# A change to a kernel

A Trainium2 kernel in raw Bass. Each change is traced through the code before it is run; then its result is given, and at the end why.

## The inputs

From the reference program:

~~~python
D_MODEL = 1024
BATCH = 1
SEQ = 512
DEPTH = 2
CTX_LEN = 256
GRID_W = 64
MIX_W = D_MODEL
FOURIER_W = MIX_W // 4
FOURIER_GROUPS = 4
FOURIER_GD = FOURIER_W // FOURIER_GROUPS
POOL_W = MIX_W // 4
POOL_WINDOWS = (2, 4, 8, 16)
POOL_GD = POOL_W // len(POOL_WINDOWS)
ATTN_W = MIX_W - FOURIER_W - POOL_W
QK_DIM = 64
V_DIM = 2 * QK_DIM
N_HEADS = ATTN_W // V_DIM
QK_W = N_HEADS * 2 * QK_DIM
Q_BLOCK = 128
ROPE_THETA = 10000.0
EPS = 1e-6
A_OFF = 0
B_OFF = A_OFF + FOURIER_W
Q_OFF = B_OFF + POOL_W
K_OFF = Q_OFF + QK_W
V_OFF = K_OFF + QK_W
G_OFF = V_OFF + ATTN_W
IN_W = G_OFF + MIX_W
HEAD_DIM = 128
RET_HEADS = D_MODEL // (2 * HEAD_DIM)
RET_DK = HEAD_DIM
RET_DV = HEAD_DIM
HGRN_HEADS = D_MODEL // (2 * HEAD_DIM)
HGRN_DK = HEAD_DIM
HGRN_DV = HEAD_DIM
RET_WIDTH = RET_HEADS * RET_DV
HGRN_WIDTH = HGRN_HEADS * HGRN_DV
MIX_WIDTH = RET_WIDTH + HGRN_WIDTH
RET_QK_W = RET_HEADS * RET_DK
HGRN_QK_W = HGRN_HEADS * HGRN_DK
IN_COLS = sum(SPLIT_SIZES)
D_FF = 2816
def setup_inputs(seed=0):
    out = dict(first_inputs(seed))
    for name, value in second_inputs(seed + 1).items():
        if name != "x":
            out[name + "_2"] = value
    return out
def setup_inputs(seed=0):
    import zlib
    import numpy as np
    out = dict(_drawn_inputs(seed))
    spreads = {}
    factors = {'norm_g': 3.99,
     'qk_norm_g': 8.0,
     'lam_vecs': 4.487,
     'subln_g': 7.383,
     'ret_norm_w_2': 26.189,
     'hgrn_norm_w_2': 27.146,
     'hgrn_lb_logits_2': 8.0,
     'norm1_w_2': 6.784,
     'norm2_w_2': 7.677,
     'ada_b_2': 3.791,
     'conv_b_2': 47.022,
     'final_norm_w_2': 7.33}
    for name, (base, spread) in spreads.items():
        noise = np.random.default_rng([zlib.crc32(name.encode()), seed]).standard_normal(out[name].shape)
        drawn = base * np.exp(spread * noise) if base else spread * noise
        out[name] = jnp.asarray(drawn.astype(out[name].dtype))
    for name, factor in factors.items():
        out[name] = (out[name] * factor).astype(out[name].dtype)
    return out
~~~

## The kernel

This version passes the check below. Parts that the changes do not touch are left out, as marked.

~~~python
import math
from collections import namedtuple
import numpy as np
import concourse.bass as bass
from concourse import mybir
F32 = mybir.dt.float32
F32R = mybir.dt.float32r
BF16 = mybir.dt.bfloat16
I32 = mybir.dt.int32
ALU = mybir.AluOpType
ACT = mybir.ActivationFunctionType
AX = mybir.AxisListType.X
# ... lines 13 to 26 left out
MOD_COLS = 512
# ... lines 28 to 43 left out
    at, places = 0, {}
# ... lines 45 to 49 left out
def lay_out(inputs):
# ... lines 51 to 59 left out
    for which, name in enumerate(("w_pool", "w_fourier")):
# ... lines 61 to 127 left out
SIGNALS = """
# ... lines 129 to 134 left out
    mod_landed0 mod_landed1 mod_done
# ... lines 136 to 156 left out
Tile = namedtuple("Tile", "stage n k ring source pair parts evac")
Chunk = namedtuple("Chunk", "place buffer landed free done source conditions outs")
# ... lines 159 to 164 left out
class Kernel:
    def __init__(self, nc, dram):
        self.nc, self.dram = nc, dram
        self.sem = Signals(*(nc.alloc_semaphore(name) for name in SIGNALS))
# ... lines 169 to 181 left out
    def place(self, name, shape, dt=F32, at=None):
# ... lines 183 to 204 left out
    def place_first(self):
# ... lines 206 to 233 left out
        self.start_rows = [self.place(f"start_mod_rows{m}", [P, D], at=at) for m, at in enumerate(places)]
# ... lines 235 to 247 left out
        self.mod_places = [self.place_mods("in", room + 16 * 3072, 1, self.conditions),
# ... lines 249 to 256 left out
    def place_second(self):
# ... lines 258 to 284 left out
        self.mixed = [self.place(f"mixed_{n}", [P, KT, TX], F32R, at=base + 16384 * j) for j, n in enumerate(("hi", "lo"))]
# ... lines 286 to 297 left out
        for tag, at in (("mixer", gates), ("ffn", gates + 16384)):
            self.mod_places.append(self.place_mods(tag, at + 4096, 2, self.place(f"conditions_{tag}", [P, 1, D], at=at)))
# ... lines 300 to 304 left out
    def modulation(self, l, first, n=1):
# ... lines 306 to 310 left out
    def weight_tile(self, name, l, n, first=0, k=KT):
        return self.dram[name][l].rearrange("(k p) n -> p k n", p=P)[:, first:first + k, n * P:(n + 1) * P]
    def plan_tiles(self):
        self.tiles, self.stage_tiles, s = [], {}, self.sem
# ... lines 315 to 318 left out
        def add(stage, n, k, ring, source, pair, parts, evac):
            self.stage_tiles.setdefault(stage, []).append(len(self.tiles))
            self.tiles.append(Tile(stage, n, k, ring, source, pair, parts, evac))
        heads = [tile + r for r in range(HEADS) for tile in (TILE_K, TILE_Q, TILE_V)]
        for l in (0, 1):
# ... lines 324 to 330 left out
            for n in range(8):
                parts = [((1 if l else 2) * (n % 2) + p, *cut) for p, cut in enumerate(LENGTHS[l])]
                add(("out", l), n, KT, 0, self.weight_tile("w_out", l, n), mixed, parts, "v")
        for l in (0, 1):
            heads = [tile + r for r in range(HEADS) for tile in (RQ, RK, RV)]
            for i, n in enumerate((*range(HF, HI), *range(HQ, HF), *range(HI, HG), *heads, *range(RG, HQ), *range(HG, 32))):
# ... lines 337 to 339 left out
            for half in (0, 1):
                for i in range(FFH):
                    for j, name in enumerate(("w_gate_2", "w_val_2")):
# ... lines 343 to 347 left out
        self.part_done, self.part_read, self.bank_free, self.evacuated = [], [], [], []
        for u, t in enumerate(self.tiles):
            done, read, free = [], [], []
            for p, (bank, _, _) in enumerate(t.parts):
# ... lines 352 to 358 left out
                free.append(occupant.get(bank))
                occupant[bank] = read[-1]
            for table, entry in ((self.part_done, done), (self.part_read, read), (self.bank_free, free)):
                table.append(entry)
            self.evacuated.append(read[-1])
        self.buffers, self.landed, self.load_after, self.round_after, self.split_after = [], [], [], [], []
        self.split, splits, at = [], [0, 0], {}
# ... lines 366 to 372 left out
        loads, inside, free = [[0, 0, 0], [0, 0, 0]], {}, []
        for u, t in enumerate(self.tiles):
# ... lines 375 to 382 left out
            else:
                if not free:
                    free = [self.last_tile(("in", 1))] * 6
# ... lines 386 to 389 left out
                before = max(free[c] for c in cells)
# ... lines 391 to 394 left out
                for c in cells:
                    free[c] = u
            loads[t.ring][slot] += 16
            self.landed.append((self.weight_landed[t.ring][slot], loads[t.ring][slot]))
    def narrow_slot(self, stage, i):
        first, skips = {"in2": (0, (10, 20)), "out2": (1, ()), "ffn": (0, (20, 21))}[stage[0]]
# ... lines 401 to 404 left out
    def plan_chunks(self):
        self.chunks, self.chunks_done = {}, {}
        done, turns, landed, last = 0, {}, [0, 0], {}
        def beside(stage, i, place, source, conditions, outs):
            nonlocal done
            turn = turns[place] = turns.get(place, -1) + 1
            buffer = turn % len(self.mod_places[place][1])
            landed[buffer] += 16
            self.chunks.setdefault((stage, i), []).append(Chunk(place, buffer, (self.mod_landed[buffer], landed[buffer]),
                                                                last.get(buffer, 0), done, source, conditions, outs))
            done += len(outs)
            last[buffer] = self.chunks_done[stage] = done
# ... lines 417 to 430 left out
        for j, (l, c) in enumerate(early):
            i = len(beside_in[0])
            first(*((("in", 0), beside_in[0][j]) if j < i else (("out", 0), j - i + 1)), l, c, (0, 1))
        for j, i in enumerate(beside_in[1]):
# ... lines 435 to 452 left out
def load_tile(k, u):
    t, sync = k.tiles[u], k.nc.sync
    if k.load_after[u]:
        sync.wait_ge(*k.load_after[u])
    sync.dma_start(k.buffers[u][0].rearrange("p (k n) -> p k n", k=t.k), t.source).then_inc(k.landed[u][0], 16)
def round_tile(k, u):
    raw, hi, _ = k.buffers[u]
    k.nc.scalar.wait_ge(*k.landed[u])
# ... lines 461 to 467 left out
    k.nc.gpsimd.wait_ge(k.sem.weight_rounded, u + 1)
    if k.split_after[u]:
        k.nc.gpsimd.wait_ge(*k.split_after[u])
    k.nc.gpsimd.tensor_tensor(lo, raw, hi.bitcast(F32), ALU.subtract).then_inc(k.sem.weight_split, 1)
def split_tile_vector(k, u):
    if k.split[u][0] is not k.sem.weight_split_v:
        return
    raw, hi, lo = k.buffers[u]
    k.nc.vector.wait_ge(k.sem.weight_rounded, u + 1)
    if k.split_after[u]:
        k.nc.vector.wait_ge(*k.split_after[u])
    k.nc.vector.tensor_tensor(lo, raw, hi.bitcast(F32), ALU.subtract).then_inc(k.sem.weight_split_v, 1)
def multiply_rows(k, u, p, rows, ready=None, after=None, spent=None):
    t, tensor = k.tiles[u], k.nc.tensor
    _, hi, lo = k.buffers[u]
    bank, first, count = t.parts[p]
    if rows[0] == 0:
        tensor.wait_ge(*k.split[u])
        if k.bank_free[u][p]:
            tensor.wait_ge(*k.bank_free[u][p])
    for q in rows:
        if ready:
            ready(q)
        cut = slice(q * P, (q + 1) * P)
        for n, (w, x) in enumerate(((hi, t.pair[0]), (hi, t.pair[1]), (lo, t.pair[0]))):
            last = tensor.matmul(k.ps[:, bank, 0:count], w[:, cut], x[q][:, first:first + count],
                                 start=(q == 0 and n == 0), stop=(q == t.k - 1 and n == 2))
        if q == t.k - 1:
            last.then_inc(k.part_done[u][p][0], 1)
        elif spent:
            last.then_inc(spent, 1)
        if after:
            after(q)
def multiply_part(k, u, p, ready=None, after=None):
    t, tensor = k.tiles[u], k.nc.tensor
    _, hi, lo = k.buffers[u]
    bank, first, count = t.parts[p]
    tensor.wait_ge(k.sem.weight_rounded, u + 1)
    if k.bank_free[u][p]:
        tensor.wait_ge(*k.bank_free[u][p])
    n = 0
    for w, x in ((hi, t.pair), (lo, t.pair[:1])):
        if w is lo:
            tensor.wait_ge(*k.split[u])
        for q in range(t.k):
            if ready and w is hi:
                ready(q)
            for rows in x:
                n += 1
                last = tensor.matmul(k.ps[:, bank, 0:count], w[:, q * P:(q + 1) * P], rows[q][:, first:first + count],
                                     start=(n == 1), stop=(n == 3 * t.k))
                if n == 3 * t.k:
                    last.then_inc(k.part_done[u][p][0], 1)
                if after and n % 3 == 0:
                    after(n // 3 - 1)
def multiply_tile(k, u, ready=None, after=None):
    for p in range(len(k.tiles[u].parts)):
        multiply_part(k, u, p, ready, after)
def multiply_staggered(k, u, lags, ready):
    for step in range(KT + lags[-1]):
        for n, lag in enumerate(lags):
            if 0 <= step - lag < KT:
# ... lines 530 to 539 stand in the diff
EARLIER_LOWS = 35
EARLY_LAGS = {3: (0, 3, 5), 4: (0, 6, 8), 5: (0, 3, 5)}
EARLY_SUMS, EARLY_SPREAD = {3: 3, 4: 5, 5: 3}, {3: 4, 4: 6, 5: 4}
BIAS_ROWS = (5, 6, 7)
def early(call):
    return KT * EARLY_CALLS.index(call), 3 * EARLY_CALLS.index(call)
def early_stage(call):
    return (("ffn", 0, 0), ("in2", 1), ("ffn", 1, 0))[EARLY_CALLS.index(call)]
def early_segment(k, call):
    return second_norm_segments(k, call // 5 if call != 4 else 1, 0 if call == 4 else 1)[0][2:]
def early_tensor(k, call):
    s, tensor, own = k.sem, k.nc.tensor, k.stage_tiles[early_stage(call)]
    rows, biases = early(call)
    def ready(q):
        tensor.wait_ge(s.early_low, rows + q + 1)
    lags = EARLY_LAGS[call]
    for step in range(KT + lags[-1]):
        for n, lag in enumerate(lags):
            if 0 <= step - lag < KT:
                multiply_rows(k, own[n], 0, (step - lag,), ready, None, s.early_spent if n == 2 else None)
        if step == EARLY_SUMS[call]:
            tensor.wait_ge(s.early_summed, rows + KT)
            for q in range(4):
                last = tensor.matmul(k.ps[:, 2, q:q + 1], k.ssq[:, q * P:(q + 1) * P], k.ones[:, 0:1], start=True, stop=True)
            last.then_inc(s.norm_summed, 1)
        if step == EARLY_SPREAD[call]:
            tensor.wait_ge(s.norm_inverted, norms_before(call) + 1)
            for q in range(4):
                over = k.roots[:, q:q + 1].broadcast_to([P, P])
                last = tensor.transpose(spread_roots(k, TX)[:, q * P:(q + 1) * P], over, k.ident)
            last.then_inc(s.norm_spread, 1)
    tensor.wait_ge(s.bias_reduced, biases + 3)
    for n in range(3):
        last = tensor.matmul(k.ps[:, 2, 4 + n:5 + n], k.bias_sums[:, n, :], k.ones[:, 0:1], start=True, stop=True)
    last.then_inc(s.bias_summed, 1)
def early_ready(k, call):
    def ready(q):
        k.nc.tensor.wait_ge(k.sem.h_low_v, EARLIER_LOWS + early(call)[0] + q + 1)
    return ready
def early_row_scalar(k, call, stage, n):
    s, scalar, (rows, _), (gain, _) = k.sem, k.nc.scalar, early(call), early_segment(k, call)
    x = k.xT[:, n, X_]
    scalar.wait_ge(*k.evacuated[k.stage_tiles[stage][n]])
    if n >= 2:
        scalar.wait_ge(s.early_summed, rows + n - 1)
    scalar.activation(k.early_squares[n % 2][:, :], x, ACT.Square).then_inc(s.early_squared, 1)
    scalar.activation(k.h2[0][:, n, :], x, ACT.Copy, scale=gain[:, n:n + 1]).then_inc(s.early_high, 1)
def early_add_vector(k, call, n):
    s, vector, rows = k.sem, k.nc.vector, early(call)[0]
    vector.wait_ge(s.early_squared, rows + n + 1)
    if n:
        vector.wait_ge(s.early_summed, rows + n)
    vector.tensor_tensor(k.ssq[:, X_], k.ssq[:, X_], k.early_squares[n % 2][:, :], ALU.add).then_inc(s.early_summed, 1)
def early_low_vector(k, call, n):
    s, vector, rows, (gain, _) = k.sem, k.nc.vector, early(call)[0], early_segment(k, call)
    vector.wait_ge(s.early_high, rows + n + 1)
    vector.scalar_tensor_tensor(k.h2[1][:, n, :], k.xT[:, n, X_], gain[:, n:n + 1], k.h2[0][:, n, :].bitcast(F32), ALU.mult,
                                ALU.subtract).then_inc(s.early_low, 1)
def bias_scalar(k, call, n):
    s, scalar, u, (_, shift) = k.sem, k.nc.scalar, k.stage_tiles[early_stage(call)][n], early_segment(k, call)
    at = early(call)[1] + n
    scalar.wait_ge(*k.landed[u])
# ... lines 602 to 616 left out
    own = k.stage_tiles[early_stage(call)]
# ... lines 618 to 623 left out
        bias_scalar(k, call, 2)
    for q in range(KT):
        if q in (5, 7):
            round_tile(k, own[3 + (q == 7)])
        if q == 5 and call != 4:
            scalar.wait_ge(s.weight_used, own[0] + 1)
            scalar_load_condition(k, 3, 0, 2)
        scalar.wait_ge(s.normed, rows_before(call) + q + 1)
        if q == KT - 1:
            scalar.wait_ge(s.weight_used, own[2] + 1)
        else:
            scalar.wait_ge(s.early_spent, (KT - 1) * rows // KT + q + 1)
        scalar.activation(k.h2[0][:, q, :], k.norm_tmp2[q % 3][:, :], ACT.Identity, bias=shift[:, q:q + 1]).then_inc(
            s.h_high, 1)
    scalar.activation(k.ssq[:, X_], spread_roots(k, TX), ACT.Copy).then_inc(s.early_moved, 1)
    scalar.wait_ge(s.bias_summed, biases // 3 + 1)
    scalar.activation(k.early_bias, k.ps[:, 2, 4:7], ACT.Copy).then_inc(s.bias_ready, 1)
    round_tile(k, own[5])
def early_norm_vector(k, call):
    s, vector, (rows, biases), (gain, shift) = k.sem, k.nc.vector, early(call), early_segment(k, call)
    own = k.stage_tiles[early_stage(call)]
    split_tile_vector(k, own[1])
    early_add_vector(k, call, KT - 1)
    early_low_vector(k, call, KT - 1)
    split_tile_vector(k, own[2])
    if call != 4:
        bias_vector(k, call, 2)
    norm_invert(k, call, TX)
    vector.wait_ge(s.norm_spread, norms_before(call) + 1)
    for turn in range(KT + 2):
        if turn < KT:
            if turn >= 3:
                vector.wait_ge(s.h_low_v, EARLIER_LOWS + rows + turn - 2)
            vector.scalar_tensor_tensor(k.norm_tmp2[turn % 3][:, :], k.xT[:, turn, X_], gain[:, turn:turn + 1],
                                        spread_roots(k, TX), ALU.mult, ALU.mult).then_inc(s.normed, 1)
        if call == 4 and turn in (2, 4):
            bias_vector(k, call, turn // 2)
        if turn >= 2:
            q = turn - 2
            vector.wait_ge(s.normed, rows_before(call) + q + 1)
            vector.wait_ge(s.h_high, rows_before(call) + q + 1)
            vector.scalar_tensor_tensor(k.h2[1][:, q, :], k.norm_tmp2[q % 3][:, :], shift[:, q:q + 1],
                                        k.h2[0][:, q, :].bitcast(F32), ALU.add, ALU.subtract).then_inc(s.h_low_v, 1)
    split_tile_vector(k, own[3])
    vector.wait_ge(s.early_moved, biases // 3 + 1)
    for n in range(3):
        if n:
            split_tile_vector(k, own[3 + n])
        product = k.ps[:, k.tiles[own[n]].parts[0][0], :]
        vector.wait_ge(s.weight_used, own[n] + 1)
        vector.tensor_tensor(product, product, k.ssq[:, X_], ALU.mult).then_inc(s.early_scaled, 1)
def finish_early(k, call, n):
    s, scalar, biases = k.sem, k.nc.scalar, early(call)[1]
    product = k.ps[:, k.tiles[k.stage_tiles[early_stage(call)][n]].parts[0][0], :]
    scalar.wait_ge(s.bias_ready, biases // 3 + 1)
    scalar.wait_ge(s.early_scaled, biases + n + 1)
    settle_scalar(k, scalar.activation(product, product, ACT.Identity, bias=k.early_bias[:, n:n + 1]))
def linear_gpsimd(k, stage, then, first=0):
    own = k.stage_tiles[stage]
    for i, u in enumerate(own):
        if first and i == 0:
# ... lines 685 to 693 stand in the diff
        early_tensor(k, call)
    for i, u in enumerate(own):
        if i >= first:
            multiply_tile(k, u, ready if i == first else None)
def linear_scalar(k, stage, then, evacuate=None, conditions=None, first=0, call=None):
    own = k.stage_tiles[stage]
    for i, u in enumerate(own):
        if i >= first and (u != own[-1] or then):
            round_tile(k, u + 1)
        if call is not None:
            if i:
                early_row_scalar(k, call, stage, i - 1)
            if i in BIAS_ROWS and (call != 4 or i == BIAS_ROWS[0]):
                bias_scalar(k, call, BIAS_ROWS.index(i))
        if conditions and i == 3:
            silu_conditions(k, *conditions, (0,))
        if evacuate:
            evacuate(u)
def linear_vector(k, stage, evacuate=None, last=None, first=0, call=None):
    own = k.stage_tiles[stage]
    for i, u in enumerate(own):
        if last and u == own[-1]:
            last()
        if i >= first and u + 1 < len(k.tiles):
            split_tile_vector(k, u + 1)
        if call is not None:
            if i:
                early_add_vector(k, call, i - 1)
                early_low_vector(k, call, i - 1)
            if i == BIAS_ROWS[1] or i > BIAS_ROWS[1] and call != 4:
                bias_vector(k, call, BIAS_ROWS.index(i) - 1)
        if evacuate:
            evacuate(u)
        sum_chunks(k, stage, i)
# ... lines 728 to 735 stand in the diff
def sum_chunk(k, c):
    vector, (conditions, w, products) = k.nc.vector, k.mod_places[c.place]
    vector.wait_ge(k.sem.condition_ready, c.conditions)
    vector.wait_ge(*c.landed)
    for n, (v, out, bias) in enumerate(c.outs):
        if c.done + n:
            vector.wait_ge(k.sem.mod_done, c.done + n)
        vector.tensor_tensor_reduce(out=products[:, :], in0=w[c.buffer][:, :], in1=conditions[:, v, :], scale=1.0,
                                    scalar=bias, op0=ALU.mult, op1=ALU.add, accum_out=out).then_inc(k.sem.mod_done, 1)
def load_condition(k, place, v, which):
    k.nc.sync.dma_start(k.mod_places[place][0][:, v, :], k.dram["conditions"][which:which + 1, :].broadcast_to(
        [P, D])).then_inc(k.sem.condition_landed, 16)
def scalar_load_condition(k, place, v, which, done=0):
    if done:
        k.nc.scalar.wait_ge(k.sem.mod_done, done)
    k.nc.scalar.dma_start(k.mod_places[place][0][:, v, :], k.dram["conditions"][which:which + 1, :].broadcast_to(
        [P, D])).then_inc(k.sem.condition_landed, 16)
def silu_conditions(k, place, earlier, rows):
    k.nc.scalar.wait_ge(k.sem.condition_landed, 16 * (earlier + len(rows)))
    for v in rows:
        row = k.mod_places[place][0][:, v, :]
        k.nc.scalar.activation(row, row, ACT.Silu).then_inc(k.sem.condition_ready, 1)
def add_squares(k, x, cut, square, n, apart=True):
    vector = k.nc.vector
    squared = vector.tensor_tensor(square, x, x, ALU.mult)
    if n == KT - 1 and apart:
        squared.then_inc(k.sem.last_squared, 1)
        return
    settle_vector(k, squared)
    added = vector.tensor_tensor(k.ssq[:, cut], k.ssq[:, cut], square, ALU.add)
    if n == (KT - 2 if apart else KT - 1):
        added.then_inc(k.sem.squares_summed, 1)
    else:
        settle_vector(k, added)
def norms_before(call):
    return call + (call > 1)
def rows_before(call):
    return 8 * (call + 1 + (call > 1))
def norm_sums(k, call):
    if call == 0:
        return [k.ps[:, 6, 0:6]]
    if call in EARLY_CALLS:
        return [k.ps[:, 2, 0:4]]
    return [k.ps[:, 4:8, 0]] if call == 1 else [k.ps[:, 2:6, 0]]
def spread_roots(k, t):
    return k.banks(4, t) if t > TX else k.banks(6, t)
def norm_tensor(k, call, t):
    s, tensor = k.sem, k.nc.tensor
    sums = [part[:, q:q + 1] for part in norm_sums(k, call) for q in range(part.shape[1])]
    def add(q, squares, start, stop):
        return tensor.matmul(sums[q], squares[:, q * P:(q + 1) * P], k.ones[:, 0:1], start=start, stop=stop)
    tensor.wait_ge(s.squares_summed, 4 if call == 6 else call + 1)
    if call == 0:
        for q in range(6):
            last = add(q, k.ssq, True, True)
    else:
        square = k.square if call == 1 else k.square2
        for q in range(4):
            add(q, k.ssq, True, False)
        tensor.wait_ge(s.last_squared, 4 if call == 6 else call + 1)
        for q in range(4):
# ... lines 797 to 822 left out
    at = 0
# ... lines 824 to 828 left out
def first_rows_vector(k):
# ... lines 830 to 837 left out
        for first, count, gain, _ in segments:
# ... lines 839 to 841 left out
    def rest(q):
        for n, (first, count, _, shift) in enumerate(segments):
# ... lines 844 to 857 left out
def first_rows_scalar(k):
# ... lines 859 to 863 left out
    for q in range(KT):
# ... lines 865 to 868 left out
        for n, (first, count, _, shift) in enumerate(segments):
# ... lines 870 to 888 left out
def later_rows_vector(k):
# ... lines 890 to 909 left out
    vector.wait_ge(*k.evacuated[u])
# ... lines 911 to 950 left out
        at = 2 * (step - CONTEXT_ROWS[0])
# ... lines 952 to 961 left out
        at = 2 * (step - CONTEXT_ROWS[0])
# ... lines 963 to 990 left out
        for first, count, gain, shift in segments:
# ... lines 992 to 1019 left out
        for first, count, gain, shift in segments:
# ... lines 1021 to 1072 left out
def first_tensor(k, l, ready):
# ... lines 1074 to 1080 left out
    for i, u in enumerate(k.stage_tiles["in", l]):
# ... lines 1082 to 1104 left out
def fourier_tensor(k, l, s):
    n, tensor = k.sem, k.nc.tensor
    if s == 3:
        tensor.wait_ge(n.group_weights_landed, 16)
        for g in range(2):
            for c, m in enumerate((k.dft_c, k.dft_ns)):
# ... lines 1111 to 1113 left out
    if s in (6, 9):
        g = (6, 9).index(s)
        tensor.wait_ge(*k.evacuated[k.stage_tiles["in", l][g]])
# ... lines 1117 to 1155 left out
    n, tensor, (first, length, g) = k.sem, k.nc.tensor, pool_parts(l)[m]
# ... lines 1157 to 1160 left out
def rope_tensor(k, l, h, r):
    n, tensor, at, own = k.sem, k.nc.tensor, HEADS * l + h, k.stage_tiles["in", l]
    if r in (0, 6):
        j = (0, 6).index(r)
        tensor.wait_ge(*k.evacuated[own[4 + 3 * h + j]])
# ... lines 1166 to 1182 left out
    if r in (8, 10):
        j = (8, 10).index(r)
        tensor.wait_ge(*k.evacuated[own[6 + 3 * h]])
# ... lines 1186 to 1197 left out
    n, tensor, at = k.sem, k.nc.tensor, unit(l, h, j)
    first, count = keys_of(j)
# ... lines 1200 to 1219 left out
def attention_tensor(k, l, s):
    n, tensor = k.sem, k.nc.tensor
    for h, j in scored_at(l, s - VALUE_LAG[l]):
        at, (first, count) = unit(l, h, j), keys_of(j)
# ... lines 1224 to 1226 left out
        chunks = range(first // P, (first + count) // P)
        for c in chunks:
            last = tensor.matmul(k.ps[:, 6, 2 * P:3 * P], value_blocks(k, h)[:, c, :], k.a_pt[:, c, :],
                                 start=(c == chunks[0]), stop=(c == chunks[-1]))
        last.then_inc(n.headed, 1)
    for h, j in scored_at(l, s - 4):
        at, (first, count) = unit(l, h, j), keys_of(j)
# ... lines 1234 to 1251 left out
        at = (s - spread) // 2
# ... lines 1253 to 1264 left out
        at = 6 * (h % 2) + c
# ... lines 1266 to 1269 left out
    n, tensor, (first, count) = k.sem, k.nc.tensor, LENGTHS[l][p]
# ... lines 1271 to 1274 left out
        at = 6 * (h % 2) + first // P + c
# ... lines 1276 to 1278 left out
    own = k.stage_tiles["in", l]
# ... lines 1280 to 1312 left out
def first_evacuate(k, l, i, p):
    n, scalar, u = k.sem, k.nc.scalar, k.stage_tiles["in", l][i]
    t = k.tiles[u]
    bank, first, count = t.parts[p]
# ... lines 1317 to 1320 left out
    elif i >= 16:
        if p == 0:
            if GATE_AT[i - 16] < 16:
                scalar.wait_ge(n.headed, unit(l, (GATE_AT[i - 16] - 4) // 3, QUERIES[l] - 1) + 1)
            elif i == 22:
                scalar.wait_ge(n.mod_done, k.chunks_done["in", l])
# ... lines 1327 to 1329 left out
        at = HEADS * l + h
# ... lines 1331 to 1378 left out
    n, scalar, (first, length, g) = k.sem, k.nc.scalar, pool_parts(l)[m]
# ... lines 1380 to 1383 left out
    n, scalar, at = k.sem, k.nc.scalar, HEADS * l + h
# ... lines 1385 to 1401 left out
    n, scalar, at = k.sem, k.nc.scalar, HEADS * l + h
# ... lines 1403 to 1417 left out
    n, scalar, at = k.sem, k.nc.scalar, unit(l, h, j)
# ... lines 1419 to 1439 left out
        at = unit(l, h, j)
# ... lines 1441 to 1444 left out
        at, (first, count) = unit(l, h, j), keys_of(j)
# ... lines 1446 to 1451 left out
        at, (first, count) = unit(l, h, j), keys_of(j)
# ... lines 1453 to 1460 left out
def norm_heads_scalar(k, l, s):
    if s == LAST_HEAD[l][0]:
        square_first_head(k, l, 3)
    for g, (heads, squared, _, rooted, _) in enumerate(HEAD_GROUPS):
# ... lines 1465 to 1491 left out
    own = k.stage_tiles["in", l]
# ... lines 1493 to 1529 left out
    bank, first, count = k.tiles[u].parts[p]
    vector.wait_ge(n.gate_curved, KT * parts_of(0) * l + parts_of(l) * (i - 16) + p + 1)
    place = place_of(k, GATE_AT[i - 16], slice(first, first + count))
    vector.scalar_tensor_tensor(place, place, 1.0, k.ps[:, bank, 0:count], ALU.add, ALU.mult).then_inc(n.evacuated_v, 1)
def pool_vector(k, l, m):
# ... lines 1535 to 1537 left out
    first, length, g = pool_parts(l)[m]
    cut, edge = slice(first, first + length), 16
    low, high, whole = slice(0, 64), slice(64, P), slice(0, P)
    vector.wait_ge(*k.evacuated[k.stage_tiles["in", l][2 + g]])
# ... lines 1542 to 1566 left out
def rope_vector(k, l, h, r):
    n, vector, at = k.sem, k.nc.vector, HEADS * l + h
# ... lines 1569 to 1579 left out
    if r in (1, 4):
        j = (1, 4).index(r)
        place, sines = (key_place, query_place)[j](k, h, X_), k.ssq[:, X_]
        vector.wait_ge(*k.evacuated[k.stage_tiles["in", l][4 + 3 * h + j]])
# ... lines 1584 to 1591 left out
        first, count = LENGTHS[0][j]
        place = key_place(k, h, slice(first, first + count))
# ... lines 1594 to 1597 left out
    n, vector, at, t = k.sem, k.nc.vector, HEADS * l + h, SPAN[l]
# ... lines 1599 to 1621 left out
def maxima_vector(k, l, h, j):
    n, vector, at = k.sem, k.nc.vector, unit(l, h, j)
    st = k.a_st[:, at % 2, :]
    vector.wait_ge(n.scored, at + 1)
    if at >= 2:
        vector.wait_ge(n.exped, 2 * at - 2)
    settle_vector(k, vector.tensor_reduce(st[:, 0:2], score_view(k, keys_of(j)[1]), AX, ALU.max))
    vector.tensor_tensor(st[:, 2:4], st[:, 0:2], k.q_scales[:, h, 1, 2 * j:2 * j + 2], ALU.mult).then_inc(n.biased, 1)
def combine_vector(k, l, h, j):
    n, vector, at = k.sem, k.nc.vector, unit(l, h, j)
    count = keys_of(j)[1]
    st, (p0, p1) = k.a_st[:, at % 2, :], k.a_p[at % 2]
    vector.wait_ge(n.exped, 2 * at + 2)
    settle_vector(k, vector.reciprocal(st[:, 5:6], st[:, 4:5]))
    settle_vector(k, vector.scalar_tensor_tensor(st[:, 6:7], k.first_sums[:, h, j:j + 1], k.small[:, l:l + 1], st[:, 5:6],
                                                 ALU.mult, ALU.mult))
    vector.scalar_tensor_tensor(p0[:, 0:count], p1[:, 0:count], st[:, 6:7], p0[:, 0:count], ALU.mult, ALU.add).then_inc(
        n.p_combined, 1)
def norm_heads_vector(k, l, s):
    if s == LAST_HEAD[l][1]:
        vary_first_heads(k, l, 2, (3,))
    for g, (heads, _, summed, rooted, spread) in enumerate(HEAD_GROUPS):
        if s == summed + len(heads):
            vary_first_heads(k, l, g, heads)
        if s == rooted + 1:
            invert_first_heads(k, l, g)
        at = (s - spread) // 2
        if 0 <= at < parts_of(l) * len(heads) and s == spread + 2 * at:
            scale_first_head(k, l, heads[at // parts_of(l)], at % parts_of(l), 7)
def vary_first_heads(k, l, g, heads):
    n, vector, blocks = k.sem, k.nc.vector, SPAN[l] // P
    vector.wait_ge(n.head_summed, HEADS * l + heads[-1] + 1)
    for h in heads:
        totals, at = k.first_sums[:, h, 0:blocks], 6 * (h % 2)
        settle_vector(k, vector.scalar_tensor_tensor(k.head_eps[:, at:at + blocks], totals, EPS, totals, ALU.mult, ALU.mult))
        last = vector.scalar_tensor_tensor(k.head_roots[:, at:at + blocks], k.ps[:, 7, at:at + blocks], 1.0 / P,
                                           k.head_eps[:, at:at + blocks], ALU.mult, ALU.add)
    last.then_inc(n.head_varied, 1)
def invert_first_heads(k, l, g):
    n, vector, roots = k.sem, k.nc.vector, roots_of_group(k, g)
    vector.wait_ge(n.head_rooted, first_groups(l) + g + 1)
    vector.reciprocal(roots, roots).then_inc(n.head_inverted, 1)
def scale_first_head(k, l, h, p, bank):
    n, vector, (first, count) = k.sem, k.nc.vector, LENGTHS[l][p]
    vector.wait_ge(n.head_spread, spread_place(l, h, p) + 1)
    value = query_place(k, h, slice(first, first + count))
    vector.scalar_tensor_tensor(value, value, k.small[:, 8 + l:9 + l], k.ps[:, bank, 0:count], ALU.mult, ALU.mult).then_inc(
        n.head_scaled, 1)
def gate_row(k, l, row):
    n, vector, t, u = k.sem, k.nc.vector, SPAN[l], k.stage_tiles["in", l][16 + row]
    vector.wait_ge(*k.evacuated[u])
    if row >= 4:
        vector.wait_ge(n.head_scaled, spread_place(l, row - 4, parts_of(l) - 1) + 1)
    elif row == 0:
        vector.wait_ge(n.f_stored, 4 * l + 2 * parts_of(l))
        vector.wait_ge(n.pool_stored, 4 * l + 2 * parts_of(l))
    value = k.proj[:, VALUE_AT[row], 0:t]
    vector.scalar_tensor_tensor(value, value, 0.5, k.proj[:, GATE_AT[row], 0:t], ALU.mult, ALU.mult).then_inc(n.row_gated, 1)
def first_gpsimd(k, l):
    own = k.stage_tiles["in", l]
    for s in range(STEPS):
# ... lines 1683 to 1689 stand in the diff
    vector.tensor_tensor(k.proj_r[:, VALUE_AT[row], 0:t], k.proj[:, VALUE_AT[row], 0:t],
                         k.proj_r[:, GATE_AT[row], 0:t].bitcast(F32), ALU.subtract).then_inc(n.row_low, 1)
def first_out_tensor(k, l):
    n, own = k.sem, k.stage_tiles["out", l]
    parts = range(parts_of(l))
    def ready(q):
        k.nc.tensor.wait_ge(n.row_low, KT * l + q + 1)
    ahead = 4 if l else KT - 1
    multiply_rows(k, own[0], 0, range(ahead), ready)
    for part in parts:
        spread_first_head(k, l, 3, part, 6 + part)
    if l:
        multiply_rows(k, own[0], 0, range(ahead, KT - 1), ready)
    else:
        multiply_rows(k, own[0], 1, range(KT - 1))
    multiply_rows(k, own[1], 0, range(ahead))
    for p in parts:
        multiply_rows(k, own[0], p, range(KT - 1, KT), ready)
    multiply_rows(k, own[1], 0, range(ahead, KT))
    if l == 0:
        multiply_rows(k, own[1], 1, range(KT))
    for u in own[2:] if l else own[2:-1]:
        multiply_tile(k, u)
    if l == 0:
        finish_first_tensor(k, own[-1])
def finish_first_tensor(k, u):
    s, tensor = k.sem, k.nc.tensor
    def beside_tokens(q):
        if q == KT - 2:
            tensor.wait_ge(s.squares_summed, 2)
            later_sums_tensor(k, k.ssq, True, False)
    def beside_context(q):
        if q == 1:
            tensor.wait_ge(s.last_squared, 1)
            later_sums_tensor(k, k.square, False, True).then_inc(s.norm_summed, 1)
        if q == 4:
            later_spread_tensor(k)
    multiply_part(k, u, 0, None, beside_tokens)
    multiply_part(k, u, 1, None, beside_context)
def first_out_scalar(k, l):
    own = k.stage_tiles["out", l]
    root_first_heads(k, l, 2)
    round_tile(k, own[1])
    round_row(k, l, KT - 1)
    for i, u in enumerate(own):
        if i and (l == 0 or i < KT - 1):
            round_tile(k, u + 1)
def first_out_vector(k, l):
    invert_first_heads(k, l, 2)
    for p in range(parts_of(l)):
        scale_first_head(k, l, 3, p, 6 + p)
    gate_row(k, l, KT - 1)
    rest_of_row(k, l, KT - 1)
    settle_vector(k, k.nc.vector.memset(k.ssq[:, 0:SPAN[l]], 0.0))
    linear_vector(k, ("out", l), first_residual(k, l),
                  (lambda: layer_vectors(k, 0, 0)) if l else lambda: later_norm_gain(k))
# ... lines 1746 to 1754 stand in the diff
    s, sync, dram = k.sem, k.nc.sync, k.dram
    sync.dma_start(k.cols[:, :], dram["columns"]).then_inc(s.columns_landed, 16)
    for half in (0, 1):
        rows = slice(half * KT // 2, (half + 1) * KT // 2)
        sync.dma_start(k.xT[:, rows, :], dram["tokens"][:, rows, :]).then_inc((s.x_landed0, s.x_landed1)[half], 16)
    load_first_chunk(k, 0)
    for v in (0, 1):
        load_condition(k, 0, v, v)
    load_start_rows(k, 0)
    load_start_rows(k, 1)
    sync.dma_start(k.squares[:, :, :], dram["squares"]).then_inc(s.consts_landed, 16)
    load_first_chunk(k, 1)
    load_start_rows(k, 2)
    load_start_rows(k, 3)
    load_first_chunk(k, 2)
    for u in (0, 1):
        load_tile(k, u)
    sync.dma_start(k.lamv[:, :, :, :].rearrange("p l a k -> p (l a k)"),
                   dram["lam_vecs"].rearrange("l a k -> (l a k)").rearrange("(o n) -> o n", o=1).broadcast_to(
                       [P, 512])).then_inc(s.lam_landed, 16)
    sync.dma_start(k.rope[:, :, :], dram["rope_axial"]).then_inc(s.rope_landed, 16)
    sync.dma_start(k.wblk[:, :, :, :, :], dram["group_weights"]).then_inc(s.group_weights_landed, 16)
def load_first_chunk(k, j):
    c = MOD_ORDER[j]
    source = k.dram["w_mod_first"].rearrange("(k p) n -> p k n", p=P)[:, :, c * MOD_COLS:(c + 1) * MOD_COLS]
    k.nc.sync.dma_start(k.mod_chunks[j][:, :, :], source).then_inc(k.first_mod_landed[j], 16)
def load_start_rows(k, m):
    n = MOD_SUMS[m]
    k.nc.sync.dma_start(k.start_rows[m][:, :], k.dram["w_mod_turned"][0, n * P:(n + 1) * P, :]).then_inc(k.sum_landed[m], 16)
def start_tensor(k):
    s, tensor = k.sem, k.nc.tensor
    tensor.wait_ge(s.conditions_ready, 1)
    first_mod_tensor(k, 0, range(KT))
    tensor.wait_ge(s.consts_landed, 16)
    tensor.wait_ge(s.squares_summed, 1)
    for q in range(6):
        last = tensor.matmul(norm_sums(k, 0)[0][:, q:q + 1], k.ssq[:, q * P:(q + 1) * P], k.ones[:, 0:1], start=True,
                             stop=True)
    last.then_inc(s.norm_summed, 1)
    first_mod_tensor(k, 1, range(4))
    tensor.wait_ge(s.norm_inverted, 1)
    for q in range(6):
        over = k.roots[:, q:q + 1].broadcast_to([P, P])
        last = tensor.transpose(spread_roots(k, TA)[:, q * P:(q + 1) * P], over, k.ident)
    last.then_inc(s.norm_spread, 1)
    turn_first_mod(k, 0)
    first_mod_tensor(k, 1, range(4, KT))
    turn_first_mod(k, 1)
    first_mod_tensor(k, 2, range(KT))
    turn_first_mod(k, 2)
def first_mod_product(k, j):
    return k.ps[0:2, (2, 3, 2)[j], :]
def first_mod_columns(k, j):
    return k.ps[:, (7, 7, 3)[j], 8 * (j % 2):8 * (j % 2) + 2 * MOD_BLOCKS]
def first_mod_tensor(k, j, rows):
    s, tensor = k.sem, k.nc.tensor
    if rows[0] == 0:
        tensor.wait_ge(k.first_mod_landed[j], 16)
    for q in rows:
        last = tensor.matmul(first_mod_product(k, j), k.act_c[:, q:2 * KT:KT], k.mod_chunks[j][:, q, :],
                             start=(q == 0), stop=(q == KT - 1))
# ... lines 1816 to 1828 left out
        first = MOD_BLOCKS * MOD_ORDER[j]
# ... lines 1830 to 1854 left out
    settle_vector(k, vector.memset(k.ssq[:, :], 0.0))
    for q in range(KT):
        vector.wait_ge(s.start_squared, q + 1)
        if q:
            vector.wait_ge(s.start_added, q)
        vector.tensor_tensor(k.ssq[:, :], k.ssq[:, :], k.head_sq[q % 2][:, :], ALU.add).then_inc(s.start_added, 1)
    vector.wait_ge(s.start_added, KT)
    vector.tensor_copy(k.small[:, 61:62], k.eps[:, :]).then_inc(s.squares_summed, 1)
    vector.wait_ge(s.columns_landed, 16)
    for l in range(2):
        vector.tensor_scalar(k.small[:, 8 + l:9 + l], k.column("subln_g", l), 1.0 - init[l], None, ALU.mult)
    sum_start_rows(k, 0)
    sum_start_rows(k, 1)
    norm_invert(k, 0, TA)
    sum_start_rows(k, 2)
    sum_start_rows(k, 3)
    vector.wait_ge(s.start_summed, 2 * len(MOD_SUMS))
def sum_start_rows(k, m):
    s, vector, n = k.sem, k.nc.vector, MOD_SUMS[m]
    conditions, _, products = k.mod_places[0]
    vector.wait_ge(s.condition_ready, 2)
    vector.wait_ge(k.sum_landed[m], 16)
    for v in (0, 1):
        if m or v:
            vector.wait_ge(s.start_summed, 2 * m + v)
        vector.tensor_tensor_reduce(out=products[:, :], in0=k.start_rows[m][:, :], in1=conditions[:, v, :], scale=1.0,
                                    scalar=k.column("b_mod", n), op0=ALU.mult, op1=ALU.add,
                                    accum_out=k.mod1[:, 0, v, n:n + 1]).then_inc(s.start_summed, 1)
def lam_dots_vector(k):
    s, vector = k.sem, k.nc.vector
    vector.wait_ge(s.lam_landed, 16)
    settle_vector(k, vector.tensor_tensor(k.lam_products[:, :, :, :], k.lamv[:, :, 0:4:2, :], k.lamv[:, :, 1:4:2, :],
                                          ALU.mult))
    vector.tensor_reduce(k.small[:, 2:6], k.lam_products[:, :, :, :].rearrange("p l a k -> p (l a) k"), AX, ALU.add).then_inc(
        s.lam_dots, 1)
def lam_scalar(k):
    scalar = k.nc.scalar
    scalar.wait_ge(k.sem.lam_dots, 1)
    scalar.activation(k.small[:, 2:6], k.small[:, 2:6], ACT.Exp).then_inc(k.sem.lam_exp, 1)
def lam_vector(k):
    s, vector = k.sem, k.nc.vector
    vector.wait_ge(s.lam_exp, 1)
    for l in range(2):
        init = 0.8 - 0.6 * math.exp(-0.3 * l)
        last = vector.scalar_tensor_tensor(k.small[:, l:l + 1], k.small[:, 2 * l + 3:2 * l + 4], -init,
                                           k.small[:, 2 * l + 2:2 * l + 3], ALU.add, ALU.subtract)
    last.then_inc(s.lam_ready, 1)
def first_norm_segments(k, l):
    return [(0, TX, k.norm_gain[:, l, 0, :], k.mod1[:, l, 0, 0:8]),
            (TX, TC, k.norm_gain[:, l, 1, :], k.mod1[:, l, 1, 0:8])]
def first_norm_gain(k, l, first, n):
    s, vector = k.sem, k.nc.vector
    for v in range(2):
        vector.scalar_tensor_tensor(k.norm_gain[:, l, v, first:first + n], k.mod1[:, l, v, 8 + first:8 + first + n], 1.0,
                                    k.column("norm_g", 8 * l + first, n), ALU.add, ALU.mult).then_inc(s.norm_gain_ready, 1)
def later_norm_gain(k):
    k.nc.vector.wait_ge(k.sem.mod_done, k.chunks_done["out", 0])
    first_norm_gain(k, 1, 0, KT)
    k.nc.vector.wait_ge(k.sem.norm_gain_ready, 6)
def first_sync(k, l):
    s, sync, own = k.sem, k.nc.sync, k.stage_tiles["in", l]
# ... lines 1916 to 1921 stand in the diff
            sync.dma_start(k.dft_ctx[:, :, :, :], k.dram["dft_ctx"]).then_inc(s.tables_landed, 16)
            sync.dma_start(k.inv_count[:, :, :], k.dram["inv_count"]).then_inc(s.tables_landed, 16)
def first_residual(k, l):
    def evacuate(u):
        t, vector, whole = k.tiles[u], k.nc.vector, slice(0, SPAN[l])
        last = l == 0 and t.n == KT - 1
        for v, (bank, first, count) in enumerate(t.parts[:1] if last else t.parts):
            x = k.xT[:, t.n, first:first + count]
            vector.wait_ge(*k.part_done[u][v])
            vector.scalar_tensor_tensor(x, k.ps[:, bank, 0:count], k.mod1[:, l, v, 16 + t.n:17 + t.n], x, ALU.mult,
                                        ALU.add).then_inc(k.sem.evacuated_v, 1)
        if last:
            vector.wait_ge(*k.part_read[u][0])
            vector.tensor_tensor(k.square[:, X_], x, x, ALU.mult).then_inc(k.sem.last_squared, 1)
            return
        vector.wait_ge(*k.evacuated[u])
        add_squares(k, k.xT[:, t.n, whole], whole, (k.square if l == 0 else k.square2)[:, whole], t.n)
    return evacuate
def bounds_vector(k):
    s, vector = k.sem, k.nc.vector
    lg, e = k.column("hgrn_lb_logits_2", 0, 8), k.small[:, 16:24]
    mx, tot = k.small[:, 24:28], k.small[:, 28:32]
    settle_vector(k, vector.tensor_tensor(mx, lg[:, 0:4], lg[:, 4:8], ALU.max))
    for l in range(2):
        last = vector.tensor_tensor(e[:, 4 * l:4 * l + 4], lg[:, 4 * l:4 * l + 4], mx, ALU.subtract)
    last.then_inc(s.bound_max, 1)
    vector.wait_ge(s.bound_exp, 1)
    settle_vector(k, vector.tensor_tensor(tot, e[:, 0:4], e[:, 4:8], ALU.add))
    settle_vector(k, vector.reciprocal(tot, tot))
    for l in range(2):
        last = vector.tensor_tensor(e[:, 4 * l:4 * l + 4], e[:, 4 * l:4 * l + 4], tot, ALU.mult)
    settle_vector(k, last)
    settle_vector(k, vector.tensor_tensor(mx, e[:, 0:4], e[:, 4:8], ALU.add))
    vector.tensor_tensor(k.bounds[:, 0, :], e[:, 0:4], e[:, 0:4], ALU.subtract)
    vector.tensor_tensor(k.bounds[:, 1, :], mx, e[:, 0:4], ALU.subtract).then_inc(s.bounds_ready, 1)
def bounds_scalar(k):
    scalar = k.nc.scalar
    scalar.wait_ge(k.sem.bound_max, 1)
    scalar.activation(k.small[:, 16:24], k.small[:, 16:24], ACT.Exp).then_inc(k.sem.bound_exp, 1)
def layer_vectors(k, l, j):
    s, vector = k.sem, k.nc.vector
    vector.wait_ge(s.mod_done, k.chunks_done[((("out", 1), ("in2", 0)), (("ffn", 0, 1), ("in2", 1)))[l][j]])
    vector.scalar_tensor_tensor(k.gains2[:, 8 * j:8 * j + 8], k.modulation(l, (SC1, SC2)[j], 8), 1.0,
                                k.column(("norm1_w_2", "norm2_w_2")[j], 8 * l, 8), ALU.add, ALU.mult).then_inc(
        s.layer_vectors_ready, 1)
    if j == 0:
        vector.wait_ge(s.bounds_ready, 1)
        settle_vector(k, vector.tensor_scalar(k.keep, k.bounds[:, l, :], -1.0, 1.0, ALU.mult, ALU.add))
    vector.wait_ge(s.layer_vectors_ready, 2 * l + j + 1)
def second_norm_segments(k, l, j):
    return [(0, TX, k.gains2[:, 8 * j:8 * j + 8], k.modulation(l, (SH1, SH2)[j], 8))]
def second_start_sync(k):
    s, sync = k.sem, k.nc.sync
    for u in k.stage_tiles["in2", 0][:3]:
        load_tile(k, u)
    sync.wait_ge(s.weight_used, k.last_tile(("out", 1)) + 1)
    sync.wait_ge(s.mod_done, k.chunks_done["out", 1])
    sync.dma_start(k.rope2[:, :, :], k.dram["rope_half"]).then_inc(s.second_tables_landed, 16)
    sync.dma_start(k.decay[:, :, :], k.dram["decay"]).then_inc(s.second_tables_landed, 16)
    for j, mask in enumerate(k.masks):
        n = min(TC, P + QK * len(LEVELS) - TC * j)
        sync.dma_start(mask[:, 0:n], k.dram["level_masks"][:, TC * j:TC * j + n]).then_inc(s.second_tables_landed, 16)
def second_residual(k, l, gate, squares):
    def evacuate(u):
# ... lines 1986 to 1990 left out
        if squares:
            vector.wait_ge(*k.evacuated[u])
# ... lines 1993 to 2002 left out
def mixer_tensor(k, l):
    own = k.stage_tiles["in2", l]
# ... lines 2005 to 2008 left out
    for i, u in enumerate(own):
# ... lines 2010 to 2013 left out
def mixer_tensor_middle(k, l, i):
    s, tensor, own, at = k.sem, k.nc.tensor, k.stage_tiles["in2", l], HEADS * l
    if i == 8:
        tensor.wait_ge(s.g_key, at + HEADS)
        tensor.wait_ge(*k.evacuated[own[7]])
# ... lines 2019 to 2023 left out
    if 9 <= i < 13:
        h = i - 9
        tensor.wait_ge(*k.evacuated[own[8 + h]])
# ... lines 2027 to 2031 left out
    if 15 <= i < 27:
        r, step = (i - 15) // 3, (i - 15) % 3
        if step == 0:
            tensor.wait_ge(*k.evacuated[own[14 + 3 * r]])
# ... lines 2036 to 2063 left out
    s, tensor, at = k.sem, k.nc.tensor, HEADS * l
# ... lines 2065 to 2152 left out
def mixer_scalar(k, l):
    own = k.stage_tiles["in2", l]
    for i, u in enumerate(own):
# ... lines 2156 to 2169 left out
def mixer_evacuate(k, l, i):
    s, scalar, u = k.sem, k.nc.scalar, k.stage_tiles["in2", l][i]
    t, at = k.tiles[u], HEADS * l
# ... lines 2173 to 2192 left out
    else:
        if t.n == RG:
            scalar.wait_ge(s.mod_done, k.chunks_done["in2", l])
# ... lines 2196 to 2198 left out
    s, scalar, at = k.sem, k.nc.scalar, HEADS * l
# ... lines 2200 to 2257 left out
    s, vector, own, at = k.sem, k.nc.vector, k.stage_tiles["in2", l], HEADS * l
# ... lines 2259 to 2306 left out
def decay_keys(k, l, h):
    vector, cut = k.nc.vector, slice(h * TX, (h + 1) * TX)
    vector.wait_ge(*k.evacuated[k.stage_tiles["in2", l][h]])
# ... lines 2310 to 2340 left out
def rotate(k, l, r, j):
    s, vector, own = k.sem, k.nc.vector, k.stage_tiles["in2", l]
    raw, to = ((k.r_out[:, r, :], k.r_q), (k.raw_k[r % 2][:, :], k.r_k))[j]
    vector.wait_ge(*k.evacuated[own[12 + 3 * r + j]])
    vector.tensor_tensor(to[:, :], raw, k.rope2[:, 0, :], ALU.mult)
    before = 2 * (HEADS * l + r) + j
# ... lines 2347 to 2370 left out
def gate_head(k, l, n):
    s, vector, value, own = k.sem, k.nc.vector, head_value(k, n), k.stage_tiles["in2", l]
    vector.wait_ge(*k.evacuated[own[28 + n if n < HEADS else 20 + n]])
# ... lines 2374 to 2381 left out
def ffn_scalar(k, l, half):
    s, scalar = k.sem, k.nc.scalar
    own = k.stage_tiles["ffn", l, half]
    def evacuate(u):
# ... lines 2386 to 2388 left out
        if u % 2 == 0:
            scalar.wait_ge(s.weight_used, u + 1)
            if i:
                scalar.wait_ge(*k.evacuated[u - 1])
            scalar.activation(k.conv[:, :], product, ACT.Identity, bias=k.column("conv_b_2", 22 * l + half * FFH + i),
                              scale=k.column("conv_w_2", 66 * l + 44 + half * FFH + i)).then_inc(s.conv_linear, 1)
        else:
            scalar.wait_ge(*k.evacuated[u - 1])
# ... lines 2397 to 2402 left out
def ffn_vector(k, l, half):
    s, vector = k.sem, k.nc.vector
    def evacuate(u):
# ... lines 2406 to 2414 left out
        else:
# ... lines 2416 to 2418 left out
            vector.wait_ge(*k.evacuated[u])
# ... lines 2420 to 2548 left out
def kernel(**inputs):
# ... lines 2550 to 2553 left out
    dram = {k: nc.dram_tensor(f"in_{k}", v.shape, mybir.dt.from_np(v.dtype), kind="ExternalInput").ap()
            for k, v in arrays.items()}
    dram["out"] = nc.dram_tensor("out", (P, KT, TX), F32, kind="ExternalOutput").ap()
# ... lines 2557 to 2564 left out
~~~

## The check

Each version is built for the chip and then run in the instruction-level simulator with its race detector on. The run must end, and the outputs must be finite and agree with the reference within bounds. A version can fail by a data race, a semaphore race, a deadlock, NaN or inf, wrong values, a read of memory that it has not written, or a refusal by the build. The simulator fills memory that was never written with NaN and refuses most reads of bytes that still belong to an earlier tile.

## Change 1, to the kernel above

~~~diff
--- before.py
+++ after.py
@@ -530,10 +530,18 @@
                 for p in range(len(k.tiles[u + n].parts)):
                     multiply_rows(k, u + n, p, (step - lag,), ready)
 def linear_sync(k, stage, first=0):
-    for i, u in enumerate(k.stage_tiles[stage][first:]):
+    own = k.stage_tiles[stage]
+    for i, u in enumerate(own):
         if stage == early_stage(4) and i in (4, 5):
             k.nc.sync.wait_ge(k.sem.bias_product, early(4)[1] + i - 2)
-        load_tile(k, u)
+        if i >= first:
+            load_tile(k, u)
+        if stage[0] == "out" and i == 3:
+            k.nc.sync.wait_ge(*k.evacuated[own[0] - 1])
+        if stage[0] != "out" and i == 4:
+            k.nc.sync.wait_ge(*k.evacuated[own[0]])
+        if i >= 2:
+            load_chunks(k, stage, i - 2)
 EARLY_CALLS = (3, 4, 5)
 EARLY_BANKS = (3, 4, 5)
 LATER_BANKS = (*EARLY_BANKS, 1, 0, 7, 6)
@@ -685,9 +693,6 @@
             split_tile(k, own[first])
         elif i >= first and (u != own[-1] or then):
             split_tile(k, u + 1)
-        if i == 1:
-            k.nc.gpsimd.wait_ge(*k.evacuated[own[0]])
-        load_chunks(k, stage, i + 1)
 def linear_tensor(k, stage, ready=None, call=None):
     own, first = k.stage_tiles[stage], 0 if call is None else 3
     if first:
@@ -728,8 +733,8 @@
 def load_chunks(k, stage, i):
     for c in k.chunks.get((stage, i), ()):
         if c.free:
-            k.nc.gpsimd.wait_ge(k.sem.mod_done, c.free)
-        k.nc.gpsimd.dma_start(k.mod_places[c.place][1][c.buffer][:, :], c.source).then_inc(c.landed[0], 16)
+            k.nc.sync.wait_ge(k.sem.mod_done, c.free)
+        k.nc.sync.dma_start(k.mod_places[c.place][1][c.buffer][:, :], c.source).then_inc(c.landed[0], 16)
 def sum_chunks(k, stage, i):
     for c in k.chunks.get((stage, i), ()):
         sum_chunk(k, c)
@@ -1683,7 +1688,6 @@
         if s % 4 == 0:
             if s:
                 split_tile(k, own[s // 4] + 1)
-            load_chunks(k, ("in", l), s // 4)
 def rest_of_row(k, l, row):
     n, vector, t = k.sem, k.nc.vector, SPAN[l]
     vector.wait_ge(n.row_high, KT * l + row + 1)
@@ -1746,9 +1750,7 @@
 def first_out_gpsimd(k, l):
     own = k.stage_tiles["out", l]
     split_tile(k, own[1])
-    k.nc.gpsimd.wait_ge(*k.evacuated[own[0] - 1])
     for i, u in enumerate(own):
-        load_chunks(k, ("out", l), i)
         if i and (l == 0 or i < KT - 1):
             split_tile(k, u + 1)
 def start_sync(k):
@@ -1916,6 +1918,8 @@
     for i, u in enumerate(own):
         if l or i > 1:
             load_tile(k, u)
+        if i >= 2:
+            load_chunks(k, ("in", l), i - 2)
         if i == 3:
             sync.wait_ge(s.weight_used, own[0] + 1)
             sync.dma_start(k.dft_x[:, :, :, :], k.dram["dft_x"]).then_inc(s.tables_landed, 16)
~~~

### Trace

**Step 1, the hunks.**
- `linear_sync`: the index `i` is now absolute instead of relative to the slice. New waits go on the sync queue: `evacuated[own[0] - 1]` at i == 3 for "out", `evacuated[own[0]]` at i == 4 for the rest. Chunk loads of index i - 2 are added.
- `linear_gpsimd`: its wait on `evacuated[own[0]]` at i == 1 and `load_chunks(k, stage, i + 1)` are removed.
- `load_chunks`: the wait on `mod_done` and the DMA move from gpsimd to sync.
- `first_gpsimd`: chunk loads are removed.
- `first_out_gpsimd`: the wait on `evacuated[own[0] - 1]` and the chunk loads are removed.
- `first_sync`: `load_chunks(k, ("in", l), i - 2)` is added.

**Step 2, legality and semaphores.** A plain f32 copy from DRAM into a [128, 1024] SBUF buffer casts nothing. The Trainium skill's DMA page allows such a load from SP. The increment stays 16. `c.free` is still awaited before a buffer is refilled, so two loads into one buffer stay apart through `mod_done`. This holds for the sync queue as it did for gpsimd.

**Step 3, which indices are loaded.** Before, the linear stages loaded indices 1 to len(own); now they load 0 to len(own) - 3. For "out" with 8 tiles the new range is 0 to 5. Is there a chunk at index 6? In ("out", 0) chunks stand at `j - i + 1`, from 1 upward, and `later_norm_gain` runs before the sum of row 7, so index 6 is possible and 7 is not. The lengths of `early` and `beside_in` are left out. If index 6 is used, `sum_chunk` waits for ever on `c.landed`; this stays open. For "in", the scalar wait on `chunks_done["in", l]` at i == 22 likely puts the last chunk at 21 or below, and 24 tiles give loads 0 to 21. For "in2", the wait at RG, i = 24, bounds them to 24, while the loads reach 29. Those two are covered.

**Step 4, order against the evacuation wait in "out".** At i = 2 the sync queue loads index 0 before the wait; at i = 3 it waits on `evacuated[own[0] - 1]`, then loads index 1. For layer 0 chunks begin at index 1, so all come after the wait. Layer 1's placement lines are left out. Elsewhere index 1 goes out before the wait on `evacuated[own[0]]` and index 2 after it, on gpsimd (i = 0, then i = 1) and on sync (i = 3, then i = 4) alike.

**Step 5, ordinary stages and the sync queue.** Vector at row i splits tile i+1, evacuates tile i, then sums chunk i. That chunk is issued after the load of own[i+2]. The load needs an older weight buffer, and the release of that buffer precedes the vector's wait if there are at least two buffers. The `load_after` table is partly left out, but no cycle shows in this shape. In the "out" stages tiles 0 to 3 are requested before sync stops for the last "in" tile, whose evacuation needs nothing from tile 4.

**Step 6, early stages: what must land before own[0] is evacuated?** The stages ("ffn", 0, 0), ("in2", 1) and ("ffn", 1, 0) are treated through `EARLY_CALLS`. Take call 3, stage ("ffn", 0, 0). The sync trips with first = 0 are:
- i = 0..3: tiles own[0] to own[3] are loaded, with chunk loads 0 and 1 at i = 2 and 3.
- i = 4: own[4] is loaded, then `k.nc.sync.wait_ge(*k.evacuated[own[0]])`.
- i = 5: only now `load_tile(k, own[5])`.

Scalar, in the norm function of the call, rounds own[3] at q = 5 and own[4] at q = 7. It then ends with:
`scalar.activation(k.early_bias, k.ps[:, 2, 4:7], ACT.Copy).then_inc(s.bias_ready, 1)`
`round_tile(k, own[5])`
`round_tile` begins with `k.nc.scalar.wait_ge(*k.landed[u])`, so scalar stops until own[5] has landed.

**Step 7, can own[0] be evacuated before that round?** The product of own[0] is unfinished until `finish_early(k, call, 0)`. That runs on scalar and starts with `scalar.wait_ge(s.bias_ready, biases // 3 + 1)`. For call 3 the value is 1, and the first increment of `bias_ready` is the activation directly before `round_tile(k, own[5])`, on the same scalar queue. If `finish_early` stood before the increment, scalar would block on itself, so it stands after it, hence after the round. Evacuation of own[0] needs this finished product; the vector side `early_scaled` only multiplies by the roots and does not add the bias.

The cycle is then: sync waits for the evacuation of own[0]; that waits for `finish_early` on scalar; scalar waits in `round_tile(own[5])` for its landing; the load of own[5] stands behind sync's wait.

**Step 8, was the old place free of this?** The removed wait stood on gpsimd, whose queue loads no weight tiles. With `first` set, gpsimd splits own[first] at i == 0, ahead of the wait at i == 1. Weight loads on sync ran on to own[5] unhindered. Only the move to the weight-loading queue closes the cycle.

**Step 9, could another call load own[5]?** The callers of `linear_sync` are left out. `second_start_sync` preloads three tiles, for ("in2", 0) only. The wait for ("in2", 1) at i in (4, 5) counts `bias_product` up to 2 and 3 within the call. That fits loads of its tiles 4 and 5 in the same loop. If some call had first = 3, the absolute index would also move this wait; that cannot be settled here. No printed line loads own[5] of ("ffn", 0, 0) ahead of its loop.

**Step 10, weighing.** The cycle at the first early stage does not depend on timing. A missing chunk at index 6 of "out" would be the same kind of failure, met earlier, but rests on unseen counts. Data races from the shifted chunk loads are only possible, with no line pointing to one. The forecast is a hang in ("ffn", 0, 0), with sync, scalar and then vector and tensor waiting.

Verdict before the run: it deadlocks (chance of passing: 8 in 100).

### Result

The version deadlocked.

~~~text
DeadlockException: Deadlock detected!
simulate(): machine quiescent with 5 timeline(s) still parked — deadlock:
  Core 0: ACT waits for SP, SP waits for DVE, DVE waits for ACT.
  Core 0: ACT is stuck at I-13873 (EventSemaphore, just before kernel.py:463): second_landed2 (Sem127) is 240 and must be >= 256. SP I-585 (DMACopy, kernel.py:457) would add 16, but comes 1 instruction after I-584, where SP is stuck; 40 more instructions would add to it.
  Core 0: SP is stuck at I-584 (EventSemaphore, just before kernel.py:457): evacuated_v (Sem134) is 56 and must be >= 57. DVE I-17404 (TensorScalarPtr, kernel.py:2417) would add 1, but comes 4 instructions after I-17397, where DVE is stuck; 127 more instructions would add to it.
  Core 0: DVE is stuck at I-17397 (EventSemaphore, just before kernel.py:479): weight_rounded (Sem128) is 109 and must be >= 110. ACT I-13874 (Activation, kernel.py:463) would add 1, but comes 1 instruction after I-13873, where ACT is stuck; 154 more instructions would add to it.
  Core 0: PE is stuck at I-7181 (EventSemaphore, just before kernel.py:517): weight_rounded (Sem128) is 109 and must be >= 110. ACT I-13874 (Activation, kernel.py:463) would add 1, but comes 1 instruction after I-13873, where ACT is stuck; 154 more instructions would add to it.
  Core 0: PL is stuck at I-1076 (EventSemaphore, just before kernel.py:471): weight_rounded (Sem128) is 109 and must be >= 197. ACT I-13874 (Activation, kernel.py:463) would add 1, but comes 1 instruction after I-13873, where ACT is stuck; 154 more instructions would add to it.
~~~

## Trying a fix

Steps 6 and 7 found it: stage ("ffn", 0, 0) starts at tile 104. ACT awaits the landing of own[5], DVE's `split_tile_vector` awaits weight_rounded 110, the round of that tile, and SP awaits evacuated_v 57 before loading it. The wait, and chunk index 2, must follow that load.

~~~diff
--- before.py
+++ after.py
@@ -539,8 +539,11 @@
         if stage[0] == "out" and i == 3:
             k.nc.sync.wait_ge(*k.evacuated[own[0] - 1])
-        if stage[0] != "out" and i == 4:
+        if stage[0] != "out" and i == 5:
             k.nc.sync.wait_ge(*k.evacuated[own[0]])
-        if i >= 2:
+            load_chunks(k, stage, 2)
+        if i >= 2 and (stage[0] == "out" or i != 4):
             load_chunks(k, stage, i - 2)
+    for i in (len(own) - 2, len(own) - 1):
+        load_chunks(k, stage, i)
 EARLY_CALLS = (3, 4, 5)
 EARLY_BANKS = (3, 4, 5)
~~~

With own[5] requested before the wait, scalar can round it, vector can split it, and own[0] can be evacuated. Chunk 2 still follows that evacuation. The added tail restores the last two indices, which the old loop reached and the shifted one dropped; it emits nothing where no chunk stands there. What remains open is a left-out `load_after` or chunk place that blocks sync later, or a race on a chunk issued before the wait. A pass is likelier than not. Chance of passing: 77 in 100.

The patched version passed the check.

The run confirms that the cycle is gone; no chip ran the patched version. The patch cures it and keeps all chunk loads on sync. In other stages, such as ("in2", 0), which got past `i == 4` before, a chunk at index 2, if one stood there, would now go out one tile load later. The stage that hung has no such chunk, since the report puts the load of own[5] directly after the wait; there only the wait had to move. The tail was not tested alone, and whether any chunk needs it is unseen. "starts at tile 104" rests on left-out stage lengths, so it is likely.

## Why change 1 failed

The rule is that a queue runs its instructions in order, so a wait holds back everything behind it. Before the change the wait stood on gpsimd, which issues no weight loads, so sync could reach own[5].

The reported edge to the evacuation of own[0] is program order on DVE: `early_norm_vector` splits own[5] at n = 2, ahead of that evacuation.

A chip would hang too: the waits are in the program, and the Trainium skill's page on debugging hangs lists unsatisfiable semaphore waits as a cause (not run).

The trace in hindsight. Steps 6 and 7 decided it: SP's wait stands before the load of own[5], while ACT rounds that tile first. The reported edge runs through DVE's `split_tile_vector(k, own[3 + n])`, which step 7 missed. Its order of `finish_early` after the round holds by the printed `bias_ready` wait and increment. That the evacuation needs the finished product rests on lines left out, so this is likely a second path.

Step 8 is right that the old place was free of the cycle, but "Only the move to the weight-loading queue closes the cycle" says too much. The patched version keeps the wait on sync, one tile load later, so the position `i == 4` is also needed.

Step 3 left the ffn stages unchecked: a stage of likely 22 tiles gives loads 0 to 19. Its doubt about index 6 did not stop the first two "out" stages, which DVE passed. The patched version loads the last two indices of each stage in `linear_sync` anyway; whether a later stage uses them stays open. Step 5's unseen `load_after` caused no earlier stop.

To carry over. When a wait moves onto another queue, list the instructions behind it there and check whether any engine needs one of them, such as the load of a weight tile, before it can produce what the wait needs, especially in stages with a special opening.
